# A change to a kernel

A Trainium2 kernel in raw Bass. Each change is traced through the code before it is run; then its result is given, and at the end why.

## The inputs

From the reference program:

~~~python
D_MODEL = 2048
BATCH = 1
SEQ = 512
DEPTH = 1
DEC_BATCH = 1
DEC_SEQ = 64
PAST_LEN = 256
CHUNK = 64
RMS_EPS = 1e-6
ROPE_BASE = 10000.0
MIX_WIDTH = D_MODEL
RET_WIDTH = MIX_WIDTH // 2
RET_HEADS = 8
RET_DV = RET_WIDTH // RET_HEADS
RET_DK = RET_DV
MLSTM_WIDTH = MIX_WIDTH - RET_WIDTH
MLSTM_HEADS = 4
MLSTM_DV = MLSTM_WIDTH // MLSTM_HEADS
MLSTM_DK = MLSTM_DV // 2
IN_SIZES = (RET_HEADS * RET_DK, RET_HEADS * RET_DK, RET_WIDTH, RET_WIDTH,
            MLSTM_HEADS * MLSTM_DK, MLSTM_HEADS * MLSTM_DK, MLSTM_WIDTH, MLSTM_WIDTH,
            MLSTM_HEADS, MLSTM_HEADS)
IN_COLS = sum(IN_SIZES)
PEER_HEADS = 8
PEER_QDIM = 256
N_KEYS = 128
N_EXPERTS = N_KEYS * N_KEYS
PEER_TOPK = 16
EXPERT_BLOCK = 128
PLE_DIM = 256
kernel_name = 'hymba_retention_mlstm_peer_stream_step'
_drawn_inputs = setup_inputs
def setup_inputs(seed: int = 0) -> dict:
    key = jax.random.key(seed)
    ks = jax.random.split(key, 32)
    def nrm(k, shape, scale):
        return scale * jax.random.normal(k, shape, jnp.float32)
    b_gates = jnp.concatenate([
        nrm(ks[10], (DEPTH, MLSTM_HEADS), 0.1),
        jnp.linspace(3.0, 6.0, MLSTM_HEADS, dtype=jnp.float32)[None, :] + nrm(ks[11], (DEPTH, MLSTM_HEADS), 0.1)],
        axis=-1)
    return {
        'x_prompt': nrm(ks[0], (BATCH, SEQ, D_MODEL), 1.0),
        'x_sample': nrm(ks[1], (DEC_BATCH, DEC_SEQ, D_MODEL), 1.0),
        'p_prompt': nrm(ks[2], (DEPTH, BATCH, SEQ, PLE_DIM), 1.0),
        'p_sample': nrm(ks[3], (DEPTH, DEC_BATCH, DEC_SEQ, PLE_DIM), 1.0),
        'state_ret': nrm(ks[4], (DEPTH, DEC_BATCH, RET_HEADS, RET_DK, RET_DV), 1.0),
        'state_mlstm_C': nrm(ks[5], (DEPTH, DEC_BATCH, MLSTM_HEADS, MLSTM_DK, MLSTM_DV), 0.5),
        'state_mlstm_n': nrm(ks[6], (DEPTH, DEC_BATCH, MLSTM_HEADS, MLSTM_DK), 0.5),
        'state_mlstm_m': nrm(ks[7], (DEPTH, DEC_BATCH, MLSTM_HEADS), 1.0),
        'g_mix': 1.0 + nrm(ks[8], (DEPTH, D_MODEL), 0.05),
        'w_in': nrm(ks[9], (DEPTH, D_MODEL, IN_COLS), D_MODEL ** -0.5),
        'b_gates': b_gates,
        'g_ret': 1.0 + nrm(ks[12], (DEPTH, RET_WIDTH), 0.05),
        'g_mlstm': 1.0 + nrm(ks[13], (DEPTH, MLSTM_WIDTH), 0.05),
        'w_out': nrm(ks[14], (DEPTH, MIX_WIDTH, D_MODEL), MIX_WIDTH ** -0.5),
        'g_ffn': 1.0 + nrm(ks[15], (DEPTH, D_MODEL), 0.05),
        'w_peer_q': nrm(ks[16], (DEPTH, D_MODEL, PEER_HEADS * PEER_QDIM), D_MODEL ** -0.5),
        'peer_keys1': nrm(ks[17], (DEPTH, N_KEYS, PEER_QDIM // 2), (PEER_QDIM // 2) ** -0.5),
        'peer_keys2': nrm(ks[18], (DEPTH, N_KEYS, PEER_QDIM // 2), (PEER_QDIM // 2) ** -0.5),
        'peer_u': nrm(ks[19], (DEPTH, N_EXPERTS, D_MODEL), D_MODEL ** -0.5),
        'peer_v': nrm(ks[20], (DEPTH, N_EXPERTS, D_MODEL), 0.5),
        'g_ple': 1.0 + nrm(ks[21], (DEPTH, D_MODEL), 0.05),
        'w_ple_gate': nrm(ks[22], (DEPTH, D_MODEL, D_MODEL), D_MODEL ** -0.5),
        'w_ple_proj': nrm(ks[23], (DEPTH, PLE_DIM, D_MODEL), PLE_DIM ** -0.5),
        'g_final': 1.0 + nrm(ks[24], (D_MODEL,), 0.05),
    }
def setup_inputs(seed=0):
    import zlib
    import numpy as np
    out = dict(_drawn_inputs(seed))
    spreads = {}
    factors = {'g_ple': 6.676}
    for name, (base, spread) in spreads.items():
        noise = np.random.default_rng([zlib.crc32(name.encode()), seed]).standard_normal(out[name].shape)
        drawn = base * np.exp(spread * noise) if base else spread * noise
        out[name] = __import__('jax').numpy.asarray(drawn.astype(out[name].dtype))
    for name, factor in factors.items():
        out[name] = (out[name] * factor).astype(out[name].dtype)
    return out
~~~

## The kernel

This version passes the check below. Parts that the changes do not touch are left out, as marked.

~~~python
from collections import Counter, deque
from contextlib import ExitStack
import numpy as np
import concourse.bass as bass
from concourse import mybir
F32 = mybir.dt.float32
U32 = mybir.dt.uint32
ALU = mybir.AluOpType
ACT = mybir.ActivationFunctionType
AX_X = mybir.AxisListType.X
P = 128
D = 2048
KT = D // P
PROMPT, SAMPLE = 512, 64
NB = PROMPT // P + 1
SB = NB - 1
# ... lines 17 to 28 left out
GROUPS = [[0], [1, 2], [3, SB]]
# ... lines 30 to 34 left out
DG = D // CG
G_RV, G_MK, G_MV, G_RG, G_MO = 6, 8, 10, 10, 12
IN_COL = [CG * i for i in range(6)] + [4 * RW + CG * i for i in range(4)] + [3 * RW, 3 * RW + CG] + [6 * RW, 6 * RW + CG]
EH, NKEY, TOPK = 8, 128, 16
HH = 2 * EH
NPICK = EH * TOPK
PAIRS = 4
PP = NPICK // PAIRS
PLE = 256
PK = PLE // P
GRP = 8
DEEP = 4
LAG = 12
ROWS = [NPICK // 2 if t == SB else NPICK for t in range(NB)]
ROW0 = [sum(ROWS[:t]) for t in range(NB)]
NROWS = sum(ROWS)
EMBEDS = [[0], [1, 2, 3], [SB]]
HALF = RD // 2
DENSE = [1, 2]
TOKENS = len(DENSE) * P
BATCH = 4
NBATCH = TOKENS // BATCH
# ... lines 57 to 68 stand in the diff
    return in_at(g, ZG) + 1 + CHAIN_AT[g][1] * x
def q_at(g, x):
    return out_at(g, DG) + CHAIN_AT[g][1] * x
# ... lines 72 to 83 stand in the diff
    return DENSE_AT[0] + DENSE_AT[1] * x
def embed_at(e, x):
    return EMBED_AT[e][0] + EMBED_AT[e][1] * x
PAIR_ROWS = [(0, 1, 16), (1, 1, 8), (2, 1, 5), (3, 1, 4), (4, 1, 3), (5, 3, 2), (8, 8, 1)]
NC = sum(n * w for _, n, w in PAIR_ROWS)
LOWEST = -3.0e38
FAR = 1.0e30
LOG_GAMMA = np.log(1.0 - 2.0 ** (-5.0 - np.arange(RH)))
M_FAR, M_ID, M_KEEP, M_FOLD = 0, P, 2 * P, 3 * P
M_IOTA = 4 * P
M_GAM = M_IOTA + P
M_ONE = M_GAM + 2 * 2 * RH
M_ROPE = M_ONE + 1
NMISC = M_ROPE + NB * RD
def constants():
    inv = np.float32(10000.0) ** (-np.arange(HALF, dtype=np.float32) / np.float32(HALF))
    pos = np.concatenate([np.arange(PROMPT), PAST + np.arange(SAMPLE), PAST + np.arange(SAMPLE)]).astype(np.float32)
    ang = (pos[:, None] * inv[None, :]).astype(np.float32)
# ... lines 102 to 115 left out
class Order:
    def __init__(self, nc, eng, name):
        self.eng, self.sem, self.n = eng, nc.alloc_semaphore(name), 0
    def did(self, ins):
        self.n += 1
        ins.then_inc(self.sem, 1)
    def wait(self):
        self.eng.wait_ge(self.sem, self.n)
class Beside:
    def __init__(self, program):
        self.program, self.at = program, -1e9
# ... lines 127 to 134 left out
def braid(*programs):
    live = [[-1e9, i, p] for i, p in enumerate(programs)]
    while live:
        first = min(live, key=lambda x: (x[0], x[1]))
        yield first[0]
        try:
            first[0] = max(first[0], next(first[2]))
        except StopIteration:
            live = [x for x in live if x is not first]
def gather_order():
    later = deque()
    for t in range(NB):
        for _ in range(3):
            if later and later[0][0] == "v":
                yield later.popleft()
        yield "c", t
        for u in range(ROW0[t], ROW0[t] + ROWS[t]):
            yield "u", u
            if t not in DENSE:
                later.append(("v", u))
            elif u % GRP == GRP - 1:
                later.append(("w", u // GRP))
            if later:
                what, x = later[0]
                if u >= (x if what == "v" else x * GRP) + LAG:
                    yield later.popleft()
    yield from later
def ring_plan():
# ... lines 163 to 170 stand in the diff
    return plan
def v_rows(x):
    return sum(max(0, min(x, ROW0[t] + ROWS[t]) - ROW0[t]) for t in range(NB) if t not in DENSE)
def block_of(row):
    return max(t for t in range(NB) if ROW0[t] <= row)
class Products:
    def __init__(self):
        self.use0, self.mm0, self.mm_after = {}, {}, []
        mm = 0
        order = []
        for g, grp in enumerate(GROUPS):
            order += [("in", g, ZG, len(grp)), ("out", g, DG, len(grp)), ("q", g, DG, 4)]
            if g == 1:
                order.append(("ple", 0, DG, len(EMBEDS[0])))
        order += [("ple", e, DG, len(EMBEDS[e])) for e in range(1, len(EMBEDS))]
        for what, g, groups, per in order:
            self.use0[what, g], self.mm0[what, g] = len(self.mm_after), mm
            for _ in range(groups):
# ... lines 189 to 197 left out
        for what, g in [("mix", 0), ("ffn", 0), ("mix", 1), ("ffn", 1), ("ple", 0), ("mix", 2), ("ffn", 2),
                        ("ple", 1), ("ple", 2)]:
# ... lines 200 to 216 left out
def build(nc, a, out):
    with ExitStack() as ctx:
        def sb(name, shape, dt=F32):
            return ctx.enter_context(nc.sbuf_tensor(name, shape, dt))
        def sem(name):
            return nc.alloc_semaphore(name)
        ring = sb("ring", [P, 8, D])
        arena = sb("arena", [P, 2 * D + 10240 + 2 * D])
# ... lines 225 to 229 left out
        eidx = sb("eidx", [P, 4, NPICK], U32)
# ... lines 231 to 256 left out
        iota, iota_p, one = misc[:, M_IOTA:M_IOTA + NC], misc[:, M_IOTA:M_IOTA + P], misc[:, M_ONE:M_ONE + 1]
        X0 = 2 * D
        X = arena[:, X0:X0 + 10240]
        B0 = X0 + 10240
        def hslot(t):
            at = (0, B0, B0 + D, 0, D)[t]
            return arena[:, at:at + D]
        def z(g, j, c0, c1):
# ... lines 265 to 268 left out
            return arena[:, at + c0:at + c1]
# ... lines 270 to 290 left out
            return z(g, 0, at, at + (blocks or n) * P)[0:MH, :]
        def v_mT(g):
            return heads(z(g, 0, Z_RK, Z_RV), 2 * MH)
        def v_C(g):
            return heads(z(g, 0, Z_RV, Z_MQ), MH)
        def v_qhT(g):
            return heads(z(g, 1, Z_RK, Z_RK + 512), MH)
        def v_smT(g):
            return heads(z(g, 1, Z_RK + 512, Z_RK + 1024), MH)
        def v_dw(g):
            return z(g, 1, Z_RV, Z_RV + 512)
        def v_mixT(g, j):
            return heads(z(g, j, Z_RK, Z_MQ), KT)
        def q_parts(g):
            n = len(GROUPS[g])
            big, small = (B0, D) if g == 0 else (X0, X0 + 5632)
            qT = arena[:, big:big + 4 * n * P].rearrange("p (c t) -> p c t", c=4)
            big += 4 * n * P
# ... lines 309 to 322 stand in the diff
        pin = ybuf[:, 0:3 * PLE].rearrange("p (b c) -> p b c", b=3)
        pT = X[:, 8192:8192 + 3 * PLE].rearrange("p (k t) -> p k t", k=PK)
        def gfin(e):
            return X[:, 0:D] if len(EMBEDS[e]) == 3 else X[:, 2 * D:3 * D]
        Wf = W[:, :, :].rearrange("p k c -> p (k c)")
        first_u, second_u = (Wf[:, x:x + TOKENS].bitcast(U32) for x in (0, TOKENS))
        first_f, second_f = Wf[:, 2 * TOKENS:3 * TOKENS], Wf[:, 3 * TOKENS:4 * TOKENS]
        indexT, weightT = Wf[:, 4 * TOKENS:6 * TOKENS], Wf[:, 6 * TOKENS:7 * TOKENS]
        def hot1(b):
            return Wf[:, 2048 + b % 2 * 512:2560 + b % 2 * 512].rearrange("p (t i) -> p t i", t=BATCH)
        def hot2(b):
            return Wf[:, 3072 + b % 2 * 512:3584 + b % 2 * 512].rearrange("p (t i) -> p t i", t=BATCH)
        def a_stage(b):
            return Wf[:, 4096 + b % 4 * 512:4608 + b % 4 * 512]
        def v_tiles(m):
            return (X[:, 0:VT * D] if m % 2 == 0 else Wf).rearrange("p (x d) -> p x d", x=VT)
        def a_chunk(c):
            at = actT[:, :, :].rearrange("p k t -> p (k t)")
# ... lines 341 to 345 left out
        grows, krows = ring[0:KT, 0, 0:4 * P], ring[:, 1, 0:2 * P]
# ... lines 347 to 359 left out
        misc_in, keys_in, gr_in, wg_in, m_in, nvs_in, sS_in, sC_in, s_out, c_out, n_out, m_out = (
            sem(x) for x in ("misc_in", "keys_in", "gains_in", "gate_w_in", "m_in", "nvs_in", "S_in", "C_in",
                             "S_out", "C_out", "n_out", "m_out"))
        x_in, hx_in = [sem("x_in0"), sem("x_in1")], [sem("hx_in0"), sem("hx_in1")]
        landed = [sem(f"w_landed{q}") for q in range(WQ)]
        used = [sem(f"w_used{q}") for q in range(WQ - 1)]
        mm = sem("products")
        z_taken, rg_taken, added, q_taken, scored, s_taken, sc_free = (
            sem(x) for x in ("z_taken", "rg_taken", "h_added", "q_taken", "scored", "s_taken", "sc_free"))
        g_t, g_c, k_t, k_c = sem("gains_turned"), sem("gains_copied"), sem("keys_turned"), sem("keys_copied")
        n_sq, n_ms, n_rt, n_rs, n_tr, n_cp, rsg_r = (
            sem("n_" + x) for x in ("squared", "mean", "rooted", "inverted", "turned", "copied", "decays"))
        g_mm, g_b, g_tr, g_row, r_dve, r_act, r_mm, r_cols = (
            sem("g_" + x) for x in ("mm", "biased", "turned", "rows", "rdve", "ract", "rmm", "cols"))
        roped, tq, te, ps_r, s_r, po_r, pu_r, su, o_c, sq_r, ms_r, rt_r, rd_r, or_n = (
            sem("r_" + x) for x in ("roped", "turned", "te", "scores", "masked", "out", "upd", "s_new", "out_c", "sq",
                                    "mean", "root", "inv", "normed"))
        tm, te_m, mxb, qh, th, te_h, wk, dwx, dwe, ps_m, s_m, po_m, pu_a, pu_b, cu_a, cu, sq_m, ms_m, rt_m, rd_m, om_c = (
            sem("l_" + x) for x in ("turned", "te", "max_bcast", "qhat", "turned_h", "te_h", "wkey", "dw_x", "dw", "scores",
# ... lines 379 to 385 stand in the diff
            sem("d_" + x) for x in ("split", "index_turned", "index_copied", "away", "hots1", "hots2", "a_mm", "a_copied", "a_turned",
                                    "a_turned_copied", "product", "added"))
        a_out = [sem(f"d_a_out{i}") for i in range(4)]
        chunk_in, tiles_in = [sem("d_chunk0"), sem("d_chunk1")], [sem("d_tiles0"), sem("d_tiles1")]
        u_used, v_used, gelud, weighted, g_in, c_ready, zeroed, folded, f_mm = (
            sem("x_" + x) for x in ("u_used", "v_used", "gelu", "weighted", "gain_in", "c_ready", "zeroed", "folded", "fold_mm"))
        p_in, wp_in, p_t, p_c, e_sig, e_proj, e_mul, e_add = (
            sem("e_" + x) for x in ("p_in", "wp_in", "p_turned", "p_copied", "sigmoid", "proj", "scaled", "added"))
        gf_in, f_sq, f_ms, f_rt, f_rs, y_ready, y_out = (
            sem("y_" + x) for x in ("gain_in", "squared", "mean", "rooted", "inverted", "ready", "out"))
        dve_o, act_o = Order(nc, nc.vector, "dve_order"), Order(nc, nc.scalar, "act_order")
        def load_w(sp, w, what, g, after_first=None):
            wv = w.rearrange("(k p) c -> p k c", p=P)
            for i in range(ZG if what == "in" else DG):
                U = prod.use0[what, g] + i
                c0 = IN_COL[i] if what == "in" else i * CG
                for q in range(WQ):
                    if U and q < WQ - 1:
                        sp.wait_ge(used[q], U)
                    elif U:
                        sp.wait_ge(mm, prod.mm_after[U - 1])
                    ks = slice(q * KQ, (q + 1) * KQ)
                    sp.dma_start(W[:, ks, :], wv[:, ks, c0:c0 + CG]).then_inc(landed[q], 16)
                if i == 0 and after_first:
                    after_first()
        def load_x(sp, t, dst, done):
            if t < SB:
                sp.dma_start(dst, a["x_prompt"][0, t * P:(t + 1) * P, :]).then_inc(done, 16)
            else:
                for c in range(2):
                    sp.dma_start(dst[c * SAMPLE:(c + 1) * SAMPLE, :], a["x_sample"][0]).then_inc(done, 16)
        def loads_of(j, g, first=0):
            return 16 * sum((2 if GROUPS[x][j] == SB else 1) for x in range(first, g + 1) if j < len(GROUPS[x]))
        def sp_chain(sp, g):
            grp, n, b0 = GROUPS[g], len(GROUPS[g]), blocks_before(g)
            if g == 1:
                sp.wait_ge(mm, prod.end("out", 0))
# ... lines 423 to 429 stand in the diff
            if g:
                sp.wait_ge(s_out, 16 * g)
                sp.dma_start(v_S(g).rearrange("p h v -> p (h v)"), s_keep).then_inc(sS_in, 16)
            def residual():
                if g:
                    sp.wait_ge(pt_r, 2 * (b0 + n))
                    sp.wait_ge(pt_m, 2 * (b0 + n))
                    for j, t in enumerate(grp):
                        load_x(sp, t, hslot(t), hx_in[j])
            load_w(sp, a["w_in"][0], "in", g)
            load_w(sp, a["w_out"][0], "out", g, residual)
            load_w(sp, a["w_peer_q"][0], "q", g)
        def sp_embed(sp, e):
# ... lines 443 to 449 stand in the diff
                sp.wait_ge(y_out, 16 * base)
            for j, t in enumerate(ts):
                if t < SB:
                    sp.dma_start(pin[:, j, :], a["p_prompt"][0, 0, t * P:(t + 1) * P, :]).then_inc(p_in, 16)
                else:
                    for c in range(2):
                        sp.dma_start(pin[c * SAMPLE:(c + 1) * SAMPLE, j, :], a["p_sample"][0, 0]).then_inc(p_in, 16)
            for k in range(PK):
                sp.dma_start(wp[:, k, :], a["w_ple_proj"][0, k * P:(k + 1) * P, :]).then_inc(wp_in, 16)
            if n < 3:
                load_final(sp, e)
            load_w(sp, a["w_ple_gate"][0], "ple", e)
            if n == 3:
                sp.wait_ge(e_proj, DG * (base + n))
                load_final(sp, e)
        def sp_dense(sp):
            for b in range(NBATCH):
                sp.wait_ge(a_c, b + 1)
# ... lines 468 to 474 stand in the diff
                if m * VT % CHUNK == 0:
                    c = m * VT // CHUNK
                    if c >= 2:
                        sp.wait_ge(at_tr, (c - 1) * CHUNK // VT)
                    for b in range(len(DENSE)):
                        sp.dma_start(a_chunk(c)[:, b, :], a_keep[b * P:(b + 1) * P, c * CHUNK * NKEY:(c + 1) * CHUNK * NKEY]
                                     ).then_inc(chunk_in[c % 2], 16)
                if m >= 2:
                    sp.wait_ge(d_done, 4 * (m - 1))
                for x in range(VT):
                    e0 = (m * VT + x) * NKEY
                    sp.dma_start(v_tiles(m)[:, x, :], a["peer_v"][0, e0:e0 + NKEY, :]).then_inc(tiles_in[m % 2], 16)
        def load_final(sp, e):
            sp.dma_start(gfin(e), a["g_final"].rearrange("(o d) -> o d", o=1).to_broadcast([P, D])).then_inc(gf_in, 16)
        def sync(sp):
            sp_chain(sp, 0)
            sp_chain(sp, 1)
# ... lines 492 to 502 left out
        def gpsimd(pool):
            for what, x in gather_order():
# ... lines 505 to 507 left out
                r = x - ROW0[t]
                ix = eidx[:, eslot(t), r:r + 1]
                slot, _, last = plan[what, x]
                if what == "u":
                    if t < SB and r % PP == 0:
                        pool.wait_ge(picked[t], r // PP + 1)
                    elif r == 0:
                        pool.wait_ge(picked[t], PAIRS)
# ... lines 516 to 520 left out
                elif last:
                    pool.wait_ge(v_used, v_rows(last[1]) + 1)
                pool.indirect_dma_start(ring[:, slot, :], None, a["peer_u" if what == "u" else "peer_v"][0], off(ix, 0)).then_inc(ring_in[slot], 16)
# ... lines 524 to 541 left out
        def pe_product(pe, what, g, n, lhs, room, at, side=None, after=None):
# ... lines 543 to 561 left out
        def pe_in(pe, g):
# ... lines 563 to 576 left out
            def room(i, j):
                if i >= 2 and G_RG <= i - 2 < G_MO:
                    pe.wait_ge(rg_taken, rg_count(g, i - 2, j))
                elif i >= 2:
# ... lines 581 to 583 left out
            side = pe_product(pe, "in", g, n, aT, room, at, braid(pe_rows(pe, g), pe_ret(pe, g), pe_mlstm(pe, g)))
# ... lines 585 to 601 left out
        def pe_ret(pe, g):
            grp, n, b0 = GROUPS[g], len(GROUPS[g]), blocks_before(g)
            for j, t in enumerate(grp):
                for f in range(2):
# ... lines 606 to 629 left out
                    elif g:
# ... lines 631 to 644 left out
        def pe_mlstm(pe, g):
            grp, n, b0 = GROUPS[g], len(GROUPS[g]), blocks_before(g)
            mT, qhT, smT, C = v_mT(g), v_qhT(g), v_smT(g), v_C(g)
            for j, t in enumerate(grp):
# ... lines 649 to 683 left out
                elif g:
# ... lines 685 to 756 left out
        def pe_scores(pe, g):
            n, b0 = len(GROUPS[g]), blocks_before(g)
            fresh = n * P - (SAMPLE if SB in GROUPS[g] else 0)
            qT = q_parts(g)[0]
            def score(i):
                for c in range(4):
                    x = HH * g + 4 * i + c
                    pe.wait_ge(q_taken, x + 1)
                    if i >= 2 and c % 2 == 0:
                        pe.wait_ge(s_taken, x - 8 + 2)
# ... lines 767 to 771 left out
            for i in range(DG):
                U = prod.use0["q", g] + i
                for q in range(WQ):
# ... lines 775 to 779 left out
                    for c in range(4):
                        if q == 0 and i >= 2 and c % 2 == 0:
                            pe.wait_ge(q_taken, HH * g + 4 * (i - 2) + c + 2)
# ... lines 783 to 795 left out
        def pe_build(pe):
            pe.wait_ge(q_taken, 3 * HH)
            pe.wait_ge(s_taken, 3 * HH)
            pe.wait_ge(split, 1)
# ... lines 800 to 844 left out
        def pe_embed(pe, e):
            ts, n, base = EMBEDS[e], len(EMBEDS[e]), embed_base(e)
            if e < 2:
                pe.wait_ge(q_taken, (2 + e) * HH)
                pe.wait_ge(s_taken, (2 + e) * HH)
# ... lines 850 to 860 left out
            pe.wait_ge(v_used, v_rows(ROW0[ts[-1]] + ROWS[ts[-1]]))
# ... lines 862 to 879 left out
            def room(i, j):
                if i >= 2:
                    pe.wait_ge(e_sig, DG * base + (i - 2) * n + j + 1)
                elif i and ts[-1] == SB:
                    pe.wait_ge(folded, 1)
            def after(i):
                for j in range(n):
                    if j:
                        pe.wait_ge(e_mul, DG * base + i * n + j)
                    elif i >= 2:
# ... lines 890 to 895 left out
        def tensor(pe):
# ... lines 897 to 905 left out
            for g in range(len(GROUPS)):
                if g == 1:
                    pe.wait_ge(q_taken, HH)
                    pe.wait_ge(s_taken, HH)
# ... lines 910 to 926 left out
        def act_in(act, g):
# ... lines 928 to 937 left out
            for j in range(n):
                junk = z(g, 0, 0, D) if g == 0 else xa(g, j)
                yield from act_rs(act, counts.stat["mix", g, j], xa(g, j), junk, at, 0.05)
            for i in range(ZG):
                for j in range(n):
# ... lines 943 to 952 left out
                    elif i < G_RG:
                        act.activation(dst, src, ACT.Identity, scale=rs).then_inc(z_taken, 1)
                    elif i < G_MO:
# ... lines 956 to 963 left out
        def act_rows(act, g):
# ... lines 965 to 967 left out
            act.copy(v_rowA(g), bank(6)[0:MH, 0:n * P]).then_inc(g_row, 1)
            act.copy(v_rowE(g, 1), bank(6)[0:MH, MAXB * P:MAXB * P + n * P]).then_inc(g_row, 1)
# ... lines 970 to 978 left out
        def act_ret(act, g):
            grp, n, b0 = GROUPS[g], len(GROUPS[g]), blocks_before(g)
            qkT, S = v_qkT(g), v_S(g)
            for j, t in enumerate(grp):
                for f in range(2):
# ... lines 984 to 987 left out
                    for s in range(2):
                        act.wait_ge(tq, 2 * r + s + 1)
                        act.copy(qkT[:, 4 * s:4 * s + 4, :], heads(bank(2 + s), 4)).then_inc(te, 1)
# ... lines 991 to 1001 left out
                    elif r == 2 * (b0 + n) - 1:
# ... lines 1003 to 1014 left out
                    act.copy(z(g, j, 4 * f * RD, 4 * (f + 1) * RD), bank(7)).then_inc(o_c, 1)
# ... lines 1016 to 1028 left out
        def act_mlstm(act, g):
# ... lines 1030 to 1037 left out
            for j, t in enumerate(grp):
# ... lines 1039 to 1043 left out
                for s in range(2):
                    act.wait_ge(tm, 2 * t + s + 1)
                    act.copy(mT[:, MH * s:MH * (s + 1), :], heads(bank(2 + s), MH)).then_inc(te_m, 1)
# ... lines 1047 to 1058 left out
                act.copy(v_qhT(g), heads(bank(2), MH)).then_inc(te_h, 1)
# ... lines 1060 to 1090 left out
                elif t == b0 + n - 1:
# ... lines 1092 to 1109 left out
                        dst = dst.rearrange("p (o l) -> p o l", o=2)
                    ins = act.activation(dst, src, ACT.Identity, scale=gT[:, 3, k:k + 1])
                ins.then_inc(done, 1)
            for j, t in enumerate(grp):
                yield in_at(g, ZG + 0.05 + 0.02 * j)
                if j == 0:
                    act.wait_ge(cu, b0 + n)
                for i in range(2):
                    act.wait_ge(pt_r, 2 * t + i + 1)
                    turned_tiles(j, t, 4 * i, (2, 6)[j] + i, mc_r)
            for half in (1, 2):
                for j, t in enumerate(grp):
                    yield out_at(g, 0.1 + 0.5 * (half - 1) + 0.02 * j)
                    if half == 1 and j == 0:
                        act.wait_ge(c_out, 16 * (4 if g == 2 else g + 1))
                    act.wait_ge(pt_m, 2 * b0 + (half - 1) * n + j + 1)
                    turned_tiles(j, t, RH + 4 * (half - 1), (2, 6)[j] + half - 1, mc_m)
        def act_scores(act, g):
# ... lines 1128 to 1134 stand in the diff
                    act_turned(act, "ffn", g, q, j, n, 1, (2, 6)[q % 2] + j)
            def exps():
# ... lines 1137 to 1143 stand in the diff
                for q in range(DG):
                    yield out_at(g, q + 1.6) if q < DG - 1 else q_at(g, 0.55)
                    turned(q)
                    if q == DG - 1:
                        act.wait_ge(added, DG * (b0 + n))
                        for j, t in enumerate(grp):
                            if j:
                                act.wait_ge(n_sq, counts.stat["ffn", g, j])
                            yield from act_rs(act, counts.stat["ffn", g, j], hslot(t), junk, lambda x: q_at(g, x), 0.6 + 0.1 * j)
                for i in range(DG):
                    done = HH * g + 4 * i
                    yield q_at(g, i + 1)
                    for c in range(4):
                        act.wait_ge(mm, prod.mm0["q", g] + 4 * i + (c | 1) + 1)
                        if i:
                            act.wait_ge(scored, done - 4 + c + 1)
                        src = bank(2 * (i % 2) + c // 2)[:, c % 2 * MAXB * P:c % 2 * MAXB * P + fresh]
                        if SB in grp:
                            act.copy(qT[:, c, fresh:n * P], src[:, fresh - SAMPLE:fresh])
                        act.copy(qT[:, c, 0:fresh], src).then_inc(q_taken, 1)
                    yield q_at(g, i + 1.4)
                    if i == 0:
                        act.wait_ge(n_rs, counts.stat["ffn", g, n - 1] + 1)
                    for c in range(4):
                        x = done + c
                        act.wait_ge(scored, done + (c | 1) + 1)
                        for j in range(n):
                            at = c % 2 * MAXB * P + j * P
# ... lines 1172 to 1178 stand in the diff
            act.copy(indexT, bank(6))
            act.copy(weightT, bank(7)[:, 0:TOKENS]).then_inc(index_c, 1)
            def hot(b):
                if b == 0:
                    act.wait_ge(index_c, 1)
                if b >= 2:
                    act.wait_ge(a_mm, b - 1)
                for x in range(BATCH):
                    t = b * BATCH + x
                    ins = act.activation(hot1(b)[:, x, :], iota_p, ACT.Abs, bias=indexT[:, t:t + 1], scale=-1.0)
                ins.then_inc(away, 1)
                act.wait_ge(away, b + 1)
                act.activation(hot1(b), hot1(b), ACT.Relu, bias=1.0, scale=-1.0).then_inc(hots1, 1)
            yield build_at(-0.8)
            hot(0)
            for b in range(NBATCH):
                if b + 1 < NBATCH:
                    yield build_at(b + 0.3)
                    hot(b + 1)
                yield build_at(b + 1.2)
                act.wait_ge(a_mm, b + 1)
                if b >= 4:
                    act.wait_ge(a_out[b % 4], 16 * (b // 4))
                act.copy(a_stage(b), bank(b % 4)).then_inc(a_c, 1)
        def act_dense(act):
            for m in range(NVG):
                yield dense_at(m - 1 + 0.3)
                act.wait_ge(at_tr, m + 1)
                if m >= 2:
                    act.wait_ge(d_done, 4 * (m - 1))
                act.copy(a_turned(m).rearrange("p b x t -> p b (x t)"), psum[:, 6:8, :]).then_inc(at_c, 1)
        def act_embed(act, e):
            ts, n, base = EMBEDS[e], len(EMBEDS[e]), embed_base(e)
            def at(x):
# ... lines 1213 to 1220 stand in the diff
            if ts[-1] != SB:
                if 1 in ts:
                    act.wait_ge(d_add, 4 * NVG)
                act.wait_ge(v_used, v_rows(ROW0[ts[-1]] + ROWS[ts[-1]]))
            for q in range(4):
                for j in range(n):
                    yield at(1 + 0.3 * q)
                    act_turned(act, "ple", e, q, j, n, 2, q if ts[-1] == SB else (q * n + j) % 6)
            for j, t in enumerate(ts):
                i = counts.stat["ple", e, j]
                if j:
                    act.wait_ge(n_sq, i)
                elif base:
                    act.wait_ge(y_out, 16 * base)
                if t == SB:
                    act.wait_ge(folded, 1)
                yield from act_rs(act, i, hslot(t), ybuf, at, 2.2 + 0.5 * j)
            for i in range(DG):
# ... lines 1239 to 1265 left out
        def act_chain(act, g):
            return braid(act_in(act, g), act_rows(act, g), act_ret(act, g), act_ret_norm(act, g), act_mlstm(act, g), act_mixed(act, g), act_scores(act, g))
# ... lines 1268 to 1275 left out
        def act_rows_gelu(act):
            for u in range(NROWS):
# ... lines 1278 to 1285 left out
                if u + 1 == ROW0[t] + ROWS[t] and t + 1 < NB:
                    load_gain(act)
        def scalar(act):
# ... lines 1289 to 1291 left out
            for i, src in enumerate(["g_ret", "g_mlstm"]):
                act.dma_start(ring[RH * i:RH * (i + 1), 0, 3 * P:4 * P], a[src][0].rearrange("(k p) -> k p", p=P)).then_inc(gr_in, 16)
# ... lines 1294 to 1302 left out
            act.copy(gT[:, :, :].rearrange("p i k -> p (i k)"), bank(7)[:, 0:4 * KT]).then_inc(g_c, 1)
            act.wait_ge(g_c, 1)
            act.wait_ge(k_t, 1)
            act.copy(keysT[:, :], bank(6)[:, 0:2 * P]).then_inc(k_c, 1)
            act.wait_ge(misc_in, 16)
            Beside(braid(act_rows_gelu(act), act_chain(act, 0), act_chain(act, 1), act_embed(act, 0), act_chain(act, 2),
                         act_sample_states(act), act_finals(act), act_build(act), act_dense(act), act_embed(act, 1), act_embed(act, 2))).finish()
        def dve_in(dve, g):
# ... lines 1311 to 1313 left out
            for j, t in enumerate(grp):
                i = counts.stat["mix", g, j]
                yield from dve_rs(dve, i, at, 0.07)
# ... lines 1317 to 1445 left out
        def dve_mlstm(dve, g):
# ... lines 1447 to 1449 left out
            for j, t in enumerate(grp):
# ... lines 1451 to 1503 left out
                elif j == 0 and g:
                    dve.wait_ge(sC_in, 16 * g)
                elif t:
# ... lines 1507 to 1548 left out
        def dve_out(dve, g):
            grp, n, b0 = GROUPS[g], len(GROUPS[g]), blocks_before(g)
            for i in range(DG):
                for j, t in enumerate(grp):
                    yield out_at(g, i + 1) + 0.02 * j
                    if i == 0 and g:
                        dve.wait_ge(hx_in[j], loads_of(j, g, 1))
                    elif i == 0:
                        dve.wait_ge(x_in[j], loads_of(j, g))
                    dve.wait_ge(mm, prod.mm0["out", g] + i * n + j + 1)
                    hc = hslot(t)[:, i * CG:(i + 1) * CG]
                    dve.tensor_tensor(hc, bank(4 * (i % 2) + j), hc, ALU.add).then_inc(added, 1)
            for j in range(n):
                yield from dve_rs(dve, counts.stat["ffn", g, j], lambda x: q_at(g, x), 0.62 + 0.1 * j)
        def sixteen(dve, vals, idx, src, spare):
            o = dve_o
            o.did(dve.max(vals[:, 0:8], src))
            o.wait()
            o.did(dve.max_index(idx[:, 0:8], vals[:, 0:8], src))
            o.did(dve.match_replace(spare, vals[:, 0:8], src, LOWEST))
            o.wait()
            o.did(dve.max(vals[:, 8:16], spare))
            o.wait()
            return dve.max_index(idx[:, 8:16], vals[:, 8:16], spare)
# ... lines 1573 to 1595 stand in the diff
                o.did(dve.tensor_copy(ti, topi))
                o.wait()
                ib = ti.rearrange("p (h t) k -> p h t k", t=2)
                o.did(dve.tensor_scalar(ib[:, :, 0, :], ib[:, :, 0, :], float(NKEY), None, ALU.mult))
                o.wait()
                for src, dst in ((tb, cand), (ib, cidx)):
                    c0 = 0
                    for r0, rows_, w in PAIR_ROWS:
                        if rows_ == 1:
                            oo = dst[:, :, c0:c0 + w]
                            y1 = src[:, :, 0, r0:r0 + 1].to_broadcast([P, 2, w])
                            y2 = src[:, :, 1, 0:w]
                        else:
                            oo = dst[:, :, c0:c0 + rows_ * w].rearrange("p h (n w) -> p h n w", n=rows_)
                            y1 = src[:, :, 0, r0:r0 + rows_].rearrange("p h (n o) -> p h n o", o=1).to_broadcast([P, 2, rows_, w])
                            y2 = src[:, :, 1, 0:w].rearrange("p h (o w) -> p h o w", o=1).to_broadcast([P, 2, rows_, w])
                        o.did(dve.tensor_tensor(oo, y1, y2, ALU.add))
                        c0 += rows_ * w
                    yield pick_at(g, i, j, 0.4)
                for e in range(2):
                    o.wait()
                    o.did(sixteen(dve, best[:, e, :], besti[:, e, :], cand[:, e, :], cand2))
                    yield pick_at(g, i, j, 0.48 + 0.06 * e)
                o.wait()
                if x >= 2:
                    dve.wait_ge(exd, x - 1)
                dve.tensor_tensor(sm, best, best[:, :, 0:1].to_broadcast([P, 2, TOPK]), ALU.subtract).then_inc(exq, 1)
                o.did(dve.tensor_copy(bestf, parts["besti"].bitcast(U32)))
                for e in range(2):
                    yield pick_at(g, i, j, 0.65 + 0.12 * e)
                    o.wait()
                    bf = bestf[:, e * TOPK:(e + 1) * TOPK].rearrange("p (k o) -> p k o", o=1)
                    io = iota.rearrange("p (o c) -> p o c", o=1)
                    o.did(dve.tensor_tensor(hot, bf.to_broadcast([P, TOPK, NC]), io.to_broadcast([P, TOPK, NC]), ALU.is_equal))
                    o.wait()
                    o.did(dve.tensor_tensor(hot, hot, cidx[:, e:e + 1, :].to_broadcast([P, TOPK, NC]), ALU.mult))
                    o.wait()
                    o.did(dve.tensor_reduce(ef[:, e * TOPK:(e + 1) * TOPK], hot, AX_X, ALU.add))
# ... lines 1634 to 1637 left out
                o.did(dve.tensor_copy(eidx[:, es, mine], ef))
                dve.wait_ge(exd, x + 1)
                o.did(dve.tensor_reduce(sums[:, 0:2], sm, AX_X, ALU.add))
                o.wait()
                o.did(dve.reciprocal(sums[:, 2:4], sums[:, 0:2]))
                o.wait()
                ins = dve.tensor_tensor(gate[:, es, mine].rearrange("p (h k) -> p h k", k=TOPK), sm,
                                        sums[:, 2:4].rearrange("p (h o) -> p h o", o=1).to_broadcast([P, 2, TOPK]), ALU.mult)
                if t == SB and i == PAIRS - 1:
# ... lines 1647 to 1651 left out
                ins.then_inc(picked[t], 1)
        def dve_build(dve):
# ... lines 1654 to 1656 left out
            dve.wait_ge(weighted, (ROW0[DENSE[-1]] + ROWS[DENSE[-1]]) // GRP)
# ... lines 1658 to 1663 left out
            dve.tensor_copy(second_f, second_u).then_inc(split, 1)
# ... lines 1665 to 1689 left out
        def dve_embed(dve, e):
# ... lines 1691 to 1698 left out
            for j in range(n):
                yield from dve_rs(dve, counts.stat["ple", e, j], at, 2.22 + 0.5 * j)
# ... lines 1701 to 1722 left out
        def dve_chain(dve, g):
            return braid(dve_in(dve, g), dve_rows(dve, g), dve_rope(dve, g), dve_ret(dve, g), dve_ret_norm(dve, g),
                         dve_mlstm(dve, g), dve_gating(dve, g), dve_out(dve, g), dve_picks(dve, g))
        def dve_gather(dve):
            last = 0
            for what, x in gather_order():
                if what == "c":
                    g = max(k for k in range(len(GROUPS)) if x in GROUPS[k])
                    i = counts.stat["ffn", g, GROUPS[g].index(x)]
                    yield ROW0[x] - 0.2
# ... lines 1733 to 1741 left out
                if what == "w":
# ... lines 1743 to 1745 left out
                    mine = gate[:, eslot(t), x * GRP - ROW0[t]:(x + 1) * GRP - ROW0[t]]
# ... lines 1747 to 1750 left out
                slot, arrival, _ = plan[what, x]
                if what == "u":
                    last = x
                    yield x
                    dve.wait_ge(ring_in[slot], 16 * arrival)
                    if c == 0 and n >= DEEP:
                        dve.wait_ge(gelud, n - DEEP + 1)
                    row = ring[:, slot, :]
                    dve.tensor_tensor_reduce(row, row, cx[:, :], 1.0, 0.0, ALU.mult, ALU.add,
                                             dots[:, n % DEEP, c:c + 1]).then_inc(u_used, 1)
                else:
                    yield last + 0.5
                    if c == 0:
                        dve.wait_ge(gelud, n + 1)
                        dve.tensor_tensor(wts[:, n % DEEP, :], gel[:, n % DEEP, :], gate[:, eslot(t), x - ROW0[t]:x - ROW0[t] + GRP],
                                          ALU.mult).then_inc(weighted, 1)
                        dve.wait_ge(weighted, n + 1)
                    dve.wait_ge(ring_in[slot], 16 * arrival)
                    if v_rows(x):
                        dve.wait_ge(v_used, v_rows(x))
                    dve.scalar_tensor_tensor(out=hslot(t), in0=ring[:, slot, :], scalar=wts[:, n % DEEP, c:c + 1],
                                             in1=hslot(t), op0=ALU.mult, op1=ALU.add).then_inc(v_used, 1)
        def vector(dve):
            dve.wait_ge(misc_in, 16)
            Beside(braid(dve_gather(dve), dve_chain(dve, 0), dve_chain(dve, 1), dve_embed(dve, 0), dve_chain(dve, 2),
# ... lines 1776 to 1788 left out
def kernel(**inputs):
    import concourse.bacc as bacc
    from concourse.bass_utils import run_bass_kernel_spmd
# ... lines 1792 to 1801 left out
    return tuple(r.results[0][f"out_{name}"] for name, _ in _OUTS)
~~~

## The check

Each version is built for the chip and then run in the instruction-level simulator with its race detector on. The run must end, and the outputs must be finite and agree with the reference within bounds. A version can fail by a data race, a semaphore race, a deadlock, NaN or inf, wrong values, a read of memory that it has not written, or a refusal by the build. The simulator fills memory that was never written with NaN and refuses most reads of bytes that still belong to an earlier tile.

## Change 1, to the kernel above

~~~diff
--- before.py
+++ after.py
@@ -57,12 +57,13 @@
 VT = 4
 NVG = NKEY // VT
 CHUNK = 8
-WIDE = (144, 384)
-CHAIN_AT = {0: (-89, 4.0), 1: (12, 4.7), 2: (172, 8.2)}
-EMBED_AT = {0: (143, 1.7), 1: (556, 0.55), 2: (700, 1.0)}
+ALONE = (144, 384)
+CHAIN_AT = {0: (-89, 4.0), 1: (12, 4.7), 2: (168, 8.2)}
+EMBED_AT = {0: (141, 1.6), 1: (548, 1.15), 2: (700, 1.0)}
 PICK_STEP = {1: 4.0, 2: 9.0}
-BUILD_AT = (398, 0.36)
-DENSE_AT = (425, 4.05)
+LATE_PICKS = {1: (150, 22.0), 2: (430, 18.0)}
+BUILD_AT = (390, 0.36)
+DENSE_AT = (417, 4.0)
 def in_at(g, x):
     return CHAIN_AT[g][0] + 5 + CHAIN_AT[g][1] * x
 def out_at(g, x):
@@ -72,12 +73,11 @@
 def pick_at(g, i, j, x):
     if g == 0:
         return q_at(0, 1.5 + x) if i == 0 else 11 * (i - 1) + 11 * x
-    return q_at(g, 1.5) + PICK_STEP[g] * (pick_turns(g).index((i, j)) + x)
+    if j == 0:
+        return q_at(g, 1.5) + PICK_STEP[g] * (i + x)
+    return LATE_PICKS[g][0] + LATE_PICKS[g][1] * (i + x)
 def pick_turns(g):
-    n = len(GROUPS[g])
-    if g == 2:
-        return [(i, j) for j in range(n) for i in range(PAIRS)]
-    return [(i, j) for i in range(PAIRS) for j in range(n)]
+    return [(i, j) for j in range(len(GROUPS[g])) for i in range(PAIRS)]
 def build_at(x):
     return BUILD_AT[0] + BUILD_AT[1] * x
 def dense_at(x):
@@ -163,8 +163,12 @@
     plan, last, arrivals = {}, {}, Counter()
     for what, x in gather_order():
         if what in "uv":
-            wide = what == "u" and WIDE[0] <= x < WIDE[1]
-            slot = x % 8 if wide else x % 4 + (4 if what == "v" else 0)
+            if x < ALONE[0]:
+                slot = x % 4 + (4 if what == "v" else 0)
+            elif x < ALONE[1]:
+                slot = x % 6
+            else:
+                slot = x % 3 + (3 if what == "v" else 0)
             arrivals[slot] += 1
             plan[what, x] = (slot, arrivals[slot], last.get(slot))
             last[slot] = (what, x)
@@ -309,14 +313,20 @@
             sc = arena[:, big:big + HH * n * P].rearrange("p (x t) -> p x t", x=HH)
             big += HH * n * P
             return qT, sc, big, small
-        def pick_parts(g):
-            _, _, big, small = q_parts(g)
+        late = ring[:, 6:8, :].rearrange("p s d -> p (s d)")
+        late_sc = late[:, 0:HH * P].rearrange("p (x t) -> p x t", x=HH)
+        def pick_parts(g, j):
+            home = late if j else arena
+            if j:
+                big, small = HH * P, HH * P + P + 4 * NC
+            else:
+                _, _, big, small = q_parts(g)
             sizes = [("sc2", P, big), ("cand", 2 * NC, big + P), ("cidx", 2 * NC, big + P + 2 * NC)]
             for name, size in [("hot", TOPK * NC), ("cand2", NC), ("top", 4 * TOPK), ("topi", 4 * TOPK), ("ti", 4 * TOPK),
                                ("best", PP), ("besti", PP), ("bestf", PP), ("sm0", PP), ("sm1", PP), ("ef", PP), ("sums", 4)]:
                 sizes.append((name, size, small))
                 small += size
-            return {name: arena[:, at:at + size] for name, size, at in sizes}
+            return {name: home[:, at:at + size] for name, size, at in sizes}
         wp = X[:, 0:2 * D].rearrange("p (k d) -> p k d", k=PK)
         ybuf = X[:, 3 * D:4 * D]
         third = X[:, 2 * D:3 * D].rearrange("p (k t) -> p k t", k=KT)
@@ -379,7 +389,7 @@
                                     "masked", "out", "upd_a", "upd_b", "c_new_a", "c_new", "sq", "mean", "root", "inv", "out_c"))
         sgd, ob_r, ob_m, pt_r, pt_m, mc_r, mc_m = (
             sem("b_" + x) for x in ("sig_r", "obuf_r", "obuf_m", "turned_r", "turned_m", "copied_r", "copied_m"))
-        exq, exd = sem("exp_ready"), sem("exp_done")
+        exq, exd, moved = sem("exp_ready"), sem("exp_done"), sem("scores_moved")
         picked = [sem(f"picked{t}") for t in range(NB)]
         ring_in = [sem(f"ring_in{i}") for i in range(8)]
         split, index_t, index_c, away, hots1, hots, a_mm, a_c, at_tr, at_c, d_done, d_add = (
@@ -423,7 +433,7 @@
                 sp.wait_ge(n_sq, counts.stat["ffn", 0, 0] + 1)
             if g == 2:
                 sp.wait_ge(picked[1], PAIRS)
-                sp.wait_ge(picked[2], PAIRS)
+                sp.wait_ge(moved, 1)
                 sp.wait_ge(y_out, 16)
             for j, t in enumerate(grp):
                 load_x(sp, t, xa(g, j), x_in[j])
@@ -443,7 +453,7 @@
             ts, n, base = EMBEDS[e], len(EMBEDS[e]), embed_base(e)
             if e == 0:
                 sp.wait_ge(picked[1], PAIRS)
-                sp.wait_ge(picked[2], PAIRS)
+                sp.wait_ge(moved, 1)
             elif e == 1:
                 sp.wait_ge(d_done, 4 * NVG)
             else:
@@ -468,7 +478,7 @@
                 sp.dma_start(a_keep[b * BATCH:(b + 1) * BATCH, :].rearrange("t (i k) -> i t k", i=NKEY),
                              a_stage(b).rearrange("p (t k) -> p t k", t=BATCH)).then_inc(a_out[b % 4], 16)
             sp.wait_ge(picked[3], PAIRS)
-            sp.wait_ge(picked[SB], PAIRS)
+            sp.wait_ge(moved, 2)
             for i in range(4):
                 sp.wait_ge(a_out[i], 16 * NBATCH // 4)
             for m in range(NVG):
@@ -1128,7 +1138,6 @@
             grp, n, b0 = GROUPS[g], len(GROUPS[g]), blocks_before(g)
             fresh = n * P - (SAMPLE if SB in grp else 0)
             qT, sc, _, _ = q_parts(g)
-            parts = pick_parts(g)
             junk = X[:, 8192:10240]
             def turned(q):
                 for j in range(n):
@@ -1137,7 +1146,7 @@
                 for at, (i, j) in enumerate(pick_turns(g)):
                     yield pick_at(g, i, j, 0.62)
                     x = PAIRS * b0 + at
-                    s = parts[f"sm{x % 2}"]
+                    s = pick_parts(g, j)[f"sm{x % 2}"]
                     act.wait_ge(exq, x + 1)
                     act.activation(s, s, ACT.Exp).then_inc(exd, 1)
             def scores():
@@ -1172,7 +1181,15 @@
                             ins = act.activation(sc[:, 4 * i + c, j * P:(j + 1) * P], bank(4 + 2 * (i % 2) + c // 2)[:, at:at + P], ACT.Identity,
                                                  scale=rs_of("ffn", g, j))
                         ins.then_inc(s_taken, 1)
-            yield from braid(scores(), exps())
+            def move():
+                yield max(q_at(g, DG + 1.5), ALONE[0] - 3)
+                act.wait_ge(s_taken, HH * (g + 1))
+                if g == 1:
+                    act.wait_ge(v_used, v_rows(ROW0[1]))
+                else:
+                    act.wait_ge(picked[2], PAIRS)
+                act.copy(late_sc, sc[:, :, P:2 * P]).then_inc(moved, 1)
+            yield from braid(scores(), exps(), move()) if g else braid(scores(), exps())
         def act_build(act):
             yield build_at(-1)
             act.wait_ge(index_t, 1)
@@ -1213,8 +1230,8 @@
                 return embed_at(e, x)
             yield at(0)
             if e < 2:
-                for t in GROUPS[e + 1]:
-                    act.wait_ge(picked[t], PAIRS)
+                act.wait_ge(picked[GROUPS[e + 1][0]], PAIRS)
+                act.wait_ge(moved, e + 1)
             act.wait_ge(n_sq, counts.stat["ple", e, 0])
             act.wait_ge(p_t, e + 1)
             act.copy(pT[:, :, 0:n * P], psum[:, 6:8, 0:n * P]).then_inc(p_c, 1)
@@ -1573,23 +1590,25 @@
         def dve_picks(dve, g):
             grp, n, b0 = GROUPS[g], len(GROUPS[g]), blocks_before(g)
             o = dve_o
-            _, sc, _, _ = q_parts(g)
-            parts = pick_parts(g)
-            def split(name, **dims):
-                return parts[name].rearrange("p (a b) -> p a b", **dims)
-            sc2, cand2, hot = parts["sc2"], parts["cand2"], split("hot", a=TOPK)
-            top, topi, ti = split("top", a=4), split("topi", a=4).bitcast(U32), split("ti", a=4)
-            cand, cidx = split("cand", a=2), split("cidx", a=2)
-            best, besti, ef = split("best", a=2), split("besti", a=2).bitcast(U32), parts["ef"]
-            bestf, sums = parts["bestf"], parts["sums"]
             for at, (i, j) in enumerate(pick_turns(g)):
                 t, x = grp[j], PAIRS * b0 + at
+                parts, sc = pick_parts(g, j), late_sc if j else q_parts(g)[1]
+                def split(name, **dims):
+                    return parts[name].rearrange("p (a b) -> p a b", **dims)
+                sc2, cand2, hot = parts["sc2"], parts["cand2"], split("hot", a=TOPK)
+                top, topi, ti = split("top", a=4), split("topi", a=4).bitcast(U32), split("ti", a=4)
+                cand, cidx = split("cand", a=2), split("cidx", a=2)
+                best, besti, ef = split("best", a=2), split("besti", a=2).bitcast(U32), parts["ef"]
+                bestf, sums = parts["bestf"], parts["sums"]
                 sm = split(f"sm{x % 2}", a=2)
                 for c in range(4):
                     yield pick_at(g, i, j, 0.08 * c)
                     o.wait()
-                    dve.wait_ge(s_taken, HH * g + 4 * i + c + 1)
-                    o.did(sixteen(dve, top[:, c, :], topi[:, c, :], sc[:, 4 * i + c, j * P:(j + 1) * P], sc2))
+                    if j:
+                        dve.wait_ge(moved, g)
+                    else:
+                        dve.wait_ge(s_taken, HH * g + 4 * i + c + 1)
+                    o.did(sixteen(dve, top[:, c, :], topi[:, c, :], sc[:, 4 * i + c, 0:P], sc2))
                 yield pick_at(g, i, j, 0.32)
                 tb = top.rearrange("p (h t) k -> p h t k", t=2)
                 o.wait()
~~~

### Trace

1. The diff, hunk by hunk.
 - Constants: `WIDE` becomes `ALONE`; `CHAIN_AT[2]`, `EMBED_AT`, `BUILD_AT` and `DENSE_AT` move; `LATE_PICKS` is new.
 - `pick_at`/`pick_turns`: j-major order for every group; j=1 gets its own times.
 - `ring_plan`: slots x%4 and 4+x%4, then x%6, then x%3 and 3+x%3.
 - `pick_parts(g, j)`: for j=1 the scratch lies in `ring[:, 6:8, :]`, with `late_sc` at its head.
 - New semaphore `moved`.
 - `sp_chain(2)`, `sp_embed(0)`, `sp_dense`, `act_embed`: `picked` of the j=1 block is replaced by `moved`.
 - `act_scores`: new `move()` copies `sc[:, :, P:2 * P]` to `late_sc`.
 - `dve_picks`: views built per turn; j=1 waits on `moved` and reads `late_sc`.

2. Constants. ROW0 = 0,128,256,384,512; NROWS 576. NC = 16+8+5+4+3+6+8 = 50. `IN_COL` has 14 entries, so ZG is taken as 14; CG 512 fits the column offsets, so DG is 4. Then in_at(1,0)=17, out_at(1,0)=83.8, q_at(1,0)=102.6, q_at(2,0)=321.6.

3. Does the late scratch fit? Two slots give 4096 columns. `late_sc` takes 2048, sc2 128 (to 2176), cand and cidx 100 each (to 2376). `small` starts at HH*P+P+4*NC = 2376, then 800+50+3*64+6*32+4 = 1238, ending at 3614. No overlap and no overrun.

4. Who else uses slots 6 and 7? For x<144, v rows 0..127 use slots 4..7; u uses 0..3. Rows of blocks 1 and 2 give "w" entries, no v gathers. With LAG 12, v127 is emitted after u139; the three extra pops at the block boundary only advance v116..v118. So no v lands past 139. From 144, x%6 gives 0..5; from 384, u has 0..2 and v 3..5. After v126 and v127, slots 6 and 7 see no gather. `grows` and `krows` are in slots 0 and 1.

5. Slot transitions. u148 takes slot 4 after v124, u149 takes slot 5 after v125: `elif last: pool.wait_ge(v_used, ...)` covers a v predecessor. u384 follows u378 in slot 0; v384 follows u381 in slot 3. The branch for u predecessors is left out, but the old plan had the same u-to-u, v-to-u and u-to-v pairs. At 396: u396, v384, u397, v385, u398, v386, then u399 needs u396 consumed, which DVE does without later gathers. The tail v sequence also needs only the v three earlier. No cycle.

6. First write of the late area. `move` for g=1 waits `v_used >= v_rows(128)` = 128, so DVE has finished reading v126 and v127, whose landings it waited for on `ring_in`. DVE's own scratch writes follow `dve.wait_ge(moved, 1)`, so that reuse is ordered too. The copy reads sc after `s_taken >= 32`; the activations that write sc raise it, 16 per group. Shapes are [P,16,128] on both sides, SBUF to SBUF on ScalarE, legal.

7. Second use, g=2: `move` waits `s_taken >= 48` and `picked[2] >= 4`. The last `picked[2]` increment is on the final gate multiply of the g=1 late turns, after the o.wait chain and `exd`. So DVE has left `late_sc` and the scratch. `moved` reaches 2 only afterwards; j=1 waits `moved >= g`. One writer in order, so no semaphore ambiguity.

8. Do removed `picked[2]`/`picked[SB]` waits leave arena bytes exposed? j=1 turns now touch late only, besides eidx and gate. j=0 scratch and sc reads are covered by `picked[1]`/`picked[3]`; the j=1 half of sc by `moved`. qT reads by TensorE ended before the `scored` waits that precede `s_taken`. So wp, pin, v_tiles and the g=2 x loads cannot overwrite live data.

9. Could ScalarE deadlock on itself? `act_embed(0)` waits `moved >= 1`, raised by the same engine. `move` is at max(q_at(1,5.5)=128.45, 141) = 141, and embed_at(0,0) = 141: an exact tie. `braid` chooses by `(x[0], x[1])`; act_chain(1) has index 2, act_embed(0) index 3. Chain 1 runs first, its inner programs having earlier work done and exps next due at 163.6. The increment is therefore issued before the wait.

10. Does `move` at 141 block what DVE needs? v127 is at 139.5 on DVE (last u139 plus 0.5), before the late picks at 150. Its gelu belongs to rows 120..127, about time 127. The order agrees. For g=2, `move` is at 366.7 and picked[2] finishes by 238; embed 1 is at 548.

11. j=0 picks of g=1 now run faster: turn i starts at 109.65+4i, while s_taken for i is issued at 102.6+4.7(i+1.4): 113.88, 118.58, 123.28 for i=1..3 against 113.65, 117.65, 121.65. DVE stalls on ScalarE. Does ScalarE need a DVE result from that gap? Exponentials are at 112.1, 116.1, 120.1, 124.1, with exq issued just before each; groups of 8 rows finish at 111, 119, 127, outside the gaps. The body of `act_rows_gelu` is left out, but `dots` and `gelud` count groups of eight. The stall clears.

12. Exponent order: x is 4..7 then 8..11 in g=1, 12..15 then 16..19 in g=2, and both engines iterate `pick_turns`. In a late turn exq is at 0.54 (161.9), Exp at 0.62, the exd use after 0.77. `sm0`/`sm1` reuse still has the `exd` wait.

13. Consumption of picks: picked[2] by 238, before row 256; SB by 430+72=502, before row 512. The eidx-slot reuse lines are left out; the SB picks only move later.

14. Build at 390 instead of 398: w47 needs u≥388, so about 388.5 on DVE, and `dve_build` waits weighted 48. Its yield is left out; build_at(-4) is 388.56, still later, and ScalarE starts at build_at(-1). No printed line shows an inversion. Dense ends at 545 by its scale and embed 1 starts at 548, a wider margin than 554.6 against 556. v511 is at 523.5, so the v_used wait of embed 1 is met.

15. Python: `yield from A if g else B` parses as the conditional; `split` reads the current turn's parts; g=0 has only j=0. The printed lines hold no remaining use of `WIDE`.

16. The riskiest new access is the ScalarE copy into slots 6 and 7; `act.wait_ge(v_used, v_rows(ROW0[1]))` and the new plan close it. The tie at 141 is closed by the braid's index. What remains is ordering risk in hidden yields around the shifted build. The forecast is a pass, with deadlock the chief alternative.

Verdict before the run: it passes the check (chance of passing: 75 in 100).

### Result

The version passed the check. It also gave the right result on a Trainium2 chip.

## Why change 1 passed

A near version deadlocked:

~~~text
DeadlockException: Deadlock detected!
simulate(): machine quiescent with 7 timeline(s) still parked — deadlock:
  Core 0: ACT waits for PE, PE waits for ACT.
  Core 0: ACT is stuck at I-9591 (TensorCopy, kernel.py:1226): d_a_turned (Sem216) is 0 and must be >= 1. PE I-5439 (Matmult, kernel.py:836) would add 1, but comes 13 instructions after I-5424, where PE is stuck; 31 more instructions would add to it.
  Core 0: PE is stuck at I-5424 (EventSemaphore, just before kernel.py:823): d_hots1 (Sem212) is 63 and must be >= 64. ACT I-9601 (Activation, kernel.py:1208) would add 1, but comes 7 instructions after I-9591, where ACT is stuck.
[cut]
~~~

From that version to this one:

~~~diff
--- before.py
+++ after.py
@@ -60,9 +60,9 @@
 ALONE = (144, 384)
 CHAIN_AT = {0: (-89, 4.0), 1: (12, 4.7), 2: (168, 8.2)}
-EMBED_AT = {0: (141, 1.6), 1: (547, 1.15), 2: (700, 1.0)}
+EMBED_AT = {0: (141, 1.6), 1: (548, 1.15), 2: (700, 1.0)}
 PICK_STEP = {1: 4.0, 2: 9.0}
 LATE_PICKS = {1: (150, 22.0), 2: (430, 18.0)}
 BUILD_AT = (390, 0.36)
-DENSE_AT = (415, 4.05)
+DENSE_AT = (417, 4.0)
 def in_at(g, x):
     return CHAIN_AT[g][0] + 5 + CHAIN_AT[g][1] * x
@@ -1183,5 +1183,5 @@
                         ins.then_inc(s_taken, 1)
             def move():
-                yield LATE_PICKS[g][0] - 9
+                yield max(q_at(g, DG + 1.5), ALONE[0] - 3)
                 act.wait_ge(s_taken, HH * (g + 1))
                 if g == 1:
~~~

ScalarE's braid must issue the last one-hot of the build before the first dense copy, which waits on TensorE. With `NBATCH` 64, `hot(63)` is yielded at `build_at(62.3)` = 390 + 22.428 = 412.428. The first `act_dense` turn is at `dense_at(-0.7)`: `DENSE_AT = (417, 4.0)` puts it at 414.2, also after the final `a_c` copy at 413.112.

The near version's `(415, 4.05)` gives 412.165. `act.wait_ge(at_tr, m + 1)` was therefore issued before `hot(63)`. The message shows this cycle: `d_a_turned` is 0 on ScalarE, while TensorE waits for `d_hots1` 64 at 63, and the increment comes 7 instructions after ScalarE's stuck copy.

The `move()` line matters too. `sp_dense` waits `moved` 2 before it loads chunks. The near version yields that copy at 430 - 9 = 421, after the dense wait; here it is at 366.7. That order would likely be a second cycle, through left-out TensorE lines; the printed part of the message does not name it, and it was not run separately. The deciding rule is in the code: `braid` issues by smallest time, and an engine stopped at a wait cannot reach its later increments.

The trace in hindsight. Step 9 came nearest to the kind of rule that decides: it ordered `move` before the embed wait on one engine. The recounts hold: 141 tie, 366.7, scratch end 3614, v511 at 523.5.

The omission is in step 14. It compared the dense end (545) with embed 1, but never the dense start (414.2) with `hot(63)` (412.428). Step 10 set `move` at 366.7 against the end of `picked[2]` and embed 1 only, not against `act_dense`, whose chunks wait for `moved` 2.

Step 2's ZG, step 5's u-predecessor branch, step 11's gelu body, step 13's eidx slots and step 14's `dve_build` yield rested on left-out lines. The simulator pass settles those doubts for the simulator, and the correct chip run agrees.

To carry over. When timeline constants that order several programs on one engine move, compute for each adjoining pair the last producing turn of one and the first waiting turn of the next. Include a new copy whose semaphore gates that second program's loads.
